# A change to a kernel

A Trainium2 kernel in raw Bass. Each change is traced through the code before it is run; then its result is given, and at the end why.

## The inputs

From the reference program:

~~~python
D_MODEL = 1024
BATCH = 1
SEQ = 512
DEPTH = 2
DEC_BATCH = 8
DEC_SEQ = 8
PAST_LEN = 4096
PAGE_SIZE = 128
N_MIXERS = 2
N_A_LAYERS = (DEPTH + 1) // 2
N_B_LAYERS = DEPTH // 2
CHUNK = 128
D_GMLP = 3 * D_MODEL
G_A = 8
GW_A = D_GMLP // G_A
D_RNN = D_MODEL
H_B = 8
BW_B = D_RNN // H_B
CONV_W = 4
LRU_C = 8.0
D_FF = ((8 * D_MODEL + 3 * 256 - 1) // (3 * 256)) * 256
EPS = 1e-6
kernel_name = "hybrid_gmlp_rglru_decode_step"
_drawn_inputs = setup_inputs
def setup_inputs(seed: int = 0) -> dict:
    key = jax.random.key(seed)
    ks = jax.random.split(key, 24)
    f32 = jnp.float32
    nrm = lambda k, shape, scale: jax.random.normal(k, shape, f32) * scale
    u = jax.random.uniform(ks[20], (N_B_LAYERS, D_RNN), f32, 0.9, 0.999)
    s = u ** (1.0 / LRU_C)
    return {
        "x_prompt": nrm(ks[0], (BATCH, SEQ, D_MODEL), 1.0),
        "x_sample": nrm(ks[1], (DEC_BATCH, DEC_SEQ, D_MODEL), 1.0),
        "state_conv": nrm(ks[2], (N_B_LAYERS, DEC_BATCH, CONV_W - 1, D_RNN), 1.0),
        "state_h": nrm(ks[3], (N_B_LAYERS, DEC_BATCH, D_RNN), 1.0),
        "norm_gains": 1.0 + nrm(ks[4], (DEPTH, 4, D_MODEL), 0.02),
        "gm_w_in": nrm(ks[5], (N_A_LAYERS, D_MODEL, 2 * D_GMLP), D_MODEL ** -0.5),
        "gm_b_in": nrm(ks[6], (N_A_LAYERS, 2 * D_GMLP), 0.02),
        "gm_ln_g": 1.0 + nrm(ks[7], (N_A_LAYERS, D_GMLP), 0.02),
        "gm_ln_b": nrm(ks[8], (N_A_LAYERS, D_GMLP), 0.02),
        "gm_w_s": nrm(ks[9], (N_A_LAYERS, G_A, CHUNK, CHUNK), CHUNK ** -0.5),
        "gm_b_s": 1.0 + nrm(ks[10], (N_A_LAYERS, G_A, CHUNK), 0.02),
        "gm_w_out": nrm(ks[11], (N_A_LAYERS, D_GMLP, D_MODEL), D_GMLP ** -0.5),
        "rg_w_in": nrm(ks[12], (N_B_LAYERS, D_MODEL, 2 * D_RNN), D_MODEL ** -0.5),
        "rg_conv_w": nrm(ks[13], (N_B_LAYERS, CONV_W, D_RNN), CONV_W ** -0.5),
        "rg_conv_b": nrm(ks[14], (N_B_LAYERS, D_RNN), 0.02),
        "rg_w_a": nrm(ks[15], (N_B_LAYERS, H_B, BW_B, BW_B), BW_B ** -0.5),
        "rg_b_a": nrm(ks[16], (N_B_LAYERS, H_B, BW_B), 0.02),
        "rg_w_x": nrm(ks[17], (N_B_LAYERS, H_B, BW_B, BW_B), BW_B ** -0.5),
        "rg_b_x": nrm(ks[18], (N_B_LAYERS, H_B, BW_B), 0.02),
        "rg_lambda": jnp.log(s) - jnp.log1p(-s),
        "rg_w_out": nrm(ks[19], (N_B_LAYERS, D_RNN, D_MODEL), D_RNN ** -0.5),
        "ffn_w_in": nrm(ks[21], (DEPTH, D_MODEL, 2 * D_FF), D_MODEL ** -0.5),
        "ffn_w_out": nrm(ks[22], (DEPTH, D_FF, D_MODEL), D_FF ** -0.5),
    }
def setup_inputs(seed=0):
    import zlib
    import numpy as np
    out = dict(_drawn_inputs(seed))
    spreads = {}
    factors = {'gm_ln_g': 2.826, 'gm_ln_b': 2.882, 'gm_b_s': 3.103, 'rg_b_a': 8.0, 'rg_b_x': 7.645}
    for name, (base, spread) in spreads.items():
        noise = np.random.default_rng([zlib.crc32(name.encode()), seed]).standard_normal(out[name].shape)
        drawn = base * np.exp(spread * noise) if base else spread * noise
        out[name] = __import__('jax').numpy.asarray(drawn.astype(out[name].dtype))
    for name, factor in factors.items():
        out[name] = (out[name] * factor).astype(out[name].dtype)
    return out
~~~

## The kernel

This version passes the check below. Parts that the changes do not touch are left out, as marked.

~~~python
from contextlib import ExitStack
import concourse.bass as bass
from concourse import mybir
F32 = mybir.dt.float32
F32R = mybir.dt.float32r
ALU = mybir.AluOpType
ACT = mybir.ActivationFunctionType
P = 128
EPS = 1e-6
BANK = 512
def plan(D, DG, DFF):
    counts = [("V", DG // 384 * 4), ("U", DG // P), ("GO", 2 * (DG // 256)), ("FI0", 2 * DFF // P),
              ("FO0", 2 * 12), ("RI", 2 * D // P), ("RO", 2 * (D // 256)), ("FI1", 2 * DFF // P),
              ("FO1", 2 * 12)]
    base, slots = {}, []
    for name, n in counts:
        base[name] = len(slots)
# ... lines 18 to 21 left out
def trunk_kernel(nc, x_prompt, x_sample, state_conv, state_h, norm_gains,
# ... lines 23 to 26 left out
    _, T, D = x_prompt.shape
    NB, NS, _ = x_sample.shape
    TS = NB * NS
    TT = T + TS
    HT = TT // 2
    KD = D // P
    DG = gm_w_out.shape[1]
    DFF = ffn_w_out.shape[1]
    GRP = gm_w_s.shape[1]
    GW = DG // GRP
    FG = GW // P
    KF = DFF // P
    CW = rg_conv_w.shape[1]
    NC = T // P
    NT = NC + 1
    assert TS == 64 and D == 1024 and GW == 384 and KF == 22 and CW == 4
# ... lines 43 to 48 stand in the diff
        def sb(name, shape, dt=F32):
            return ctx.enter_context(nc.sbuf_tensor(name, shape, dt))
        def sem(name):
            return ctx.enter_context(nc.semaphore(name))
        xT = sb("xT", [P, KD, TT])
        hh = sb("hh", [P, KD, TT], F32R)
        hl = sb("hl", [P, KD, TT], F32R)
# ... lines 56 to 60 left out
        whi = sb("whi", [P, 4, 1024], F32R)
        wlo = sb("wlo", [P, 4, 1024], F32R)
        acc = sb("acc", [P, NT * P])
        tmp = sb("tmp", [P, 3, TT])
        rb = sb("rb", [P, TT])
        par = sb("par", [P, 152])
        hist = sb("hist", [P, KD, 32])
        ident = sb("ident", [P, P])
        ones = sb("ones", [P, P])
# ... lines 70 to 73 left out
        stats = sb("stats", [P, NT, GRP, 6])
        mv = sb("mv", [P, NT, 2])
        lnr = sb("lnr", [P, NT])
# ... lines 77 to 92 stand in the diff
            return ap2.unsqueeze(2).to_broadcast([ap2.shape[0], ap2.shape[1], n])
        def halves(ap2):
            return ap2.rearrange("p (h n) -> p h n", h=2)
        def pair(m, lo=0, hi=HT):
# ... lines 97 to 99 left out
        def yt(k):
            return yb[:, bass.ds(k * TT, TT)]
# ... lines 102 to 104 left out
        xin = [wide[0:(P if c < NC else TS), c * D:(c + 1) * D] for c in range(NT)]
# ... lines 106 to 123 left out
        def xbt(h):
            return wide[:, h * XB:h * XB + TT]
        def xc(h):
            return wide[:, XC0 + h * TT:XC0 + (h + 1) * TT]
# ... lines 128 to 131 left out
        def gain(layer, i, k):
            c = (layer * 4 + i) * KD + k
            return par[:, c:c + 1]
# ... lines 135 to 137 left out
        lo_ready = sem("weights_lo_ready")
        unit_done = sem("unit_done")
        pair_free = [sem(f"pair_free{m}") for m in range(4)]
        h_pair_used = sem("h_pair_used")
        a_hi = sem("wide_hi_ready")
        a_lo = sem("wide_lo_ready")
        h_hi = sem("h_hi_ready")
        h_lo = sem("h_lo_ready")
# ... lines 146 to 151 stand in the diff
        lnrow_landed = [sem("lnrow_landed0"), sem("lnrow_landed1")]
        v_stored = [sem("v_stored0"), sem("v_stored1")]
# ... lines 154 to 158 left out
        x_turned, x_ready = sem("x_turned"), sem("x_ready")
        ws_masked, ws_turned, ws_ready = sem("ws_masked"), sem("ws_turned"), sem("ws_ready")
        sq_ready, sq_added = sem("squares_ready"), sem("squares_added")
        tok_done, std_ready, diag_ready = sem("tok_done"), sem("std_ready"), sem("diag_ready")
        rtok_ready = sem("rtok_ready")
        bc_done, rb_ready = sem("bc_done"), sem("rb_ready")
        v_tile_done, z_evicted, z_act = sem("v_tile_done"), sem("z_evicted"), sem("z_activated")
        z_stats, var_ready, lnstd_ready, ln_ready = sem("z_stats"), sem("var_ready"), sem("lnstd_ready"), sem("lnr_ready")
        ln_half, ln_done = sem("ln_half"), sem("ln_done")
        mix_done = sem("mix_done")
# ... lines 169 to 175 stand in the diff
        hb_ready = sem("half_bias_ready")
# ... lines 177 to 189 stand in the diff
        for name, add in (("U", (GRP, GRP, GRP, DG // P)), ("GO", (2,) * 4), ("FI0", (KF // 2,) * 4),
                          ("FO0", (2,) * 4), ("RI", (8,) * 4), ("RO", (2,) * 4), ("FI1", (KF // 2,) * 4),
                          ("FO1", (2,) * 4)):
            free0[name] = list(count)
# ... lines 194 to 199 stand in the diff
        KO = {"GO": DG // P, "FO0": KF, "RO": KD, "FO1": KF}
        def out_units(name):
            k = KO[name]
# ... lines 203 to 223 stand in the diff
            sp.dma_start(brow, gm_b_in[0, DG:2 * DG].partition_broadcast(P)).then_inc(brow_landed, 16)
            for j, (v, r) in enumerate(((rg_conv_w[0], 32), (rg_conv_b, 8), (rg_b_a[0], 8), (rg_b_x[0], 8), (rg_lambda, 8))):
                at = (0, 32, 40, 48, 56)[j]
                src = v if j in (2, 3) else v.rearrange("w (k p) -> (w k) p", p=P)
                sp.dma_start(praw2[at:at + r], src).then_inc(par2_landed, 16)
            sp.dma_start(sraw[0:24], state_conv[0].rearrange("b w d -> (b w) d")).then_inc(par2_landed, 16)
            sp.dma_start(sraw[24:32], state_h[0]).then_inc(par2_landed, 16)
            sp.dma_start(wraw, gm_w_s[0].rearrange("g t s -> t g s")).then_inc(ws_landed, 16)
            sp.dma_start(bsrow[:, :, :], gm_b_s[0].partition_broadcast(P)).then_inc(bs_landed, 16)
# ... lines 233 to 239 stand in the diff
                                 rows(wv, 2 * P * j, 2, c0, GW)).then_inc(landed[slot(4 + j)], 16)
# ... lines 241 to 247 stand in the diff
                                     rows(w, 0, KD, cols[c], P)).then_inc(landed[slot(first + c)], 16)
            def out_phase(name, w):
                units = out_units(name)
# ... lines 251 to 257 stand in the diff
                                     rows(w, k * P, nk, c0, 4 * P)).then_inc(landed[slot(first + j)], 16)
# ... lines 259 to 273 left out
            sp.wait_ge(so_copied, 1)
            st = wide[0:36, NT * D:(NT + 1) * D]
            sp.dma_start(p_conv[0, 0], st[0:3]).then_inc(out_stored, 16)
# ... lines 277 to 287 stand in the diff
        def _(pe):
            def mm(out, w, x, start, stop):
                return pe.matmul(out, w, x, start=start, stop=stop)
            def three(m, hi_w, lo_w, k, first, last):
                a, b = ps[:, 2 * m, 0:HT], ps[:, 2 * m + 1, 0:HT]
                mm(a, hi_w, hh[:, k, 0:HT], first, False)
                mm(b, hi_w, hh[:, k, HT:TT], first, False)
                mm(a, hi_w, hl[:, k, 0:HT], False, False)
                mm(b, hi_w, hl[:, k, HT:TT], False, False)
# ... lines 297 to 324 stand in the diff
                    pe.wait_ge(lo_ready, i * 4 + (n + 1))
# ... lines 326 to 335 stand in the diff
                                pe.wait_ge(z_evicted, i * NT + (NT * (g - 1) + t + 1))
                            r = P if t < NC else TS
# ... lines 338 to 340 left out
                            mm(o, hl[:, k, c], wh, False, False)
                            last = mm(o, hh[:, k, c], wl, False, k == KD - 1)
# ... lines 343 to 351 stand in the diff
            for g in range(GRP):
                at = 4 * BANK + BANK + g * P if g < 4 else 6 * BANK + g * P - 4 * P
                if g == 4:
                    pe.wait_ge(rb_ready, 1)
# ... lines 356 to 405 left out
            def out_phase(name):
# ... lines 407 to 438 stand in the diff
                        if k == KD - 1:
                            last.then_inc(unit_done, 1)
# ... lines 441 to 469 left out
            first_tiles("RI")
            f0 = free0["RI"]
            for u in range(4, 9):
                tile_unit(base["RI"] + u, u % 4, f0[u % 4] + u // 4, False)
# ... lines 474 to 485 left out
                tile_unit(base["RI"] + u, e % 4, f0[e % 4] + e // 4, u == 15)
# ... lines 487 to 489 left out
            out_phase("FO1")
            for k in range(KD):
# ... lines 492 to 519 stand in the diff
                    if base[name] <= n < base[name] + 24 and (n - base[name]) % 12 >= 10:
                        return 512
# ... lines 522 to 538 stand in the diff
                return wide[:, k * TT:(k + nk) * TT]
            def wide_hi(name, s):
                units = out_units(name)
                j = s % len(units)
                k, nk = units[j]
# ... lines 544 to 549 left out
                at = 2 * (j % 4)
                act.activation(hh[:, at:at + nk, :].rearrange("p k n -> p (k n)"), source(name, k, nk),
                               ACT.Copy).then_inc(a_hi, 1)
            act.wait_ge(par1_turned, 1)
            act.activation(par[:, 0:88], ps[:, 0, 0:88], ACT.Copy).then_inc(par1_ready, 1)
            split_hi(0, 2 * GW)
# ... lines 556 to 562 stand in the diff
            split_hi(3, 2 * GW)
            act.wait_ge(consts, 3)
            std_of(0)
            def v_gelu(g, i=0):
                for t in range(NT):
                    act.wait_ge(z_evicted, i * NT + (NT * g + t + 1))
# ... lines 569 to 608 left out
            def out_phase(name):
                units = out_units(name)
                per, q = len(units), NORM[name]
                for s in range(2 * per):
# ... lines 613 to 617 left out
                    if s % per == per - 1:
                        G = s // per
# ... lines 620 to 622 left out
                        for m in range(4):
# ... lines 624 to 643 stand in the diff
            def silu(name, i, c):
                act.wait_ge(pair_free[c], i + (free0[name][c] + 1))
# ... lines 646 to 668 left out
            first_tiles("RI", 1, 0)
# ... lines 670 to 677 left out
            act.wait_ge(sp_ready, 1)
            for h in range(KD):
                e = 9 + h
                act.wait_ge(gates_done, h + 1)
# ... lines 682 to 689 stand in the diff
                act.activation(halves(xbt(h)), pair(e % 4), ACT.Tanh, scale=0.5, bias=hbx[:, h:h + 1])\
# ... lines 691 to 700 stand in the diff
                y_gelu(v, 24 + v)
            out_phase("RO")
            ffn_in("FI1", 1, "FO1")
# ... lines 704 to 709 stand in the diff
                s = slot(n)
                dve.wait_ge(hi_ready, i * per + (n + 1))
                dve.tensor_tensor(wlo[:, s, 0:width], stage[:, s, 0:width], whi[:, s, 0:width].bitcast(F32),
                                  ALU.subtract).then_inc(lo_ready, 1)
            def width_of(n):
                for name in ("FO0", "FO1"):
# ... lines 716 to 729 stand in the diff
                dve.wait_ge(rtok_ready, q + 1)
                dve.tensor_tensor(diag.rearrange("p (c t) -> p c t", c=NT),
                                  ident[:, :].unsqueeze(1).to_broadcast([P, NT, P]),
                                  bc3(rtok[:, :], P), ALU.mult).then_inc(diag_ready, 1)
# ... lines 734 to 737 left out
            def wide_lo(name, s):
                units = out_units(name)
                j = s % len(units)
                k, nk = units[j]
                at = 2 * (j % 4)
                src0 = (GATE0 if name == "RO" else 0) + k * TT
                dve.wait_ge(a_hi, AB[name] + s + 1)
# ... lines 745 to 755 stand in the diff
                if k + 1 < KD:
                    x_tile(k + 1)
                if k < 2:
                    split_lo(k, 2 * GW)
                h_low(k, 0, 0, 0)
                add_squares(0, k)
                if k == 4:
                    split_lo(2, 2 * GW)
            split_lo(3, 2 * GW)
            diag_of(0)
            def v_evict(g, i=0):
                for t in range(NT):
                    if t < NC:
                        dve.wait_ge(v_tile_done, i * NC + (NC * g + t + 1))
# ... lines 770 to 787 left out
            def softplus():
# ... lines 789 to 803 left out
                step(dve.tensor_scalar(w[1], w[4], 2.0 / 19, None, ALU.mult))
                for odd in range(17, 1, -2):
# ... lines 806 to 812 stand in the diff
            split_lo(5, 2 * GW)
# ... lines 814 to 877 left out
            for x in (DG // P - 2, DG // P - 1):
# ... lines 879 to 885 stand in the diff
                        split_lo(n + 2, width_of(n + 2))
                    if s + 2 < 2 * per:
                        wide_lo(name, s + 2)
                    if s % per == per - 1:
# ... lines 890 to 909 stand in the diff
            def ffn_evict(name, i, c, gated0, first=False):
                n = base[name] + c
                dve.wait_ge(unit_done, i * 4 + (n + 1))
# ... lines 913 to 938 left out
            first_tiles("RI", (0, 3), 1, 0)
            n0, f0 = base["RI"], free0["RI"]
            def conv(u):
                dve.wait_ge(tap0, u + 1)
                xs = xc(u)[:, T:TT].rearrange("p (b t) -> p b t", b=NB)
                for w in range(1, CW):
# ... lines 945 to 950 left out
                        dve.wait_ge(tap_chain, 5 * u + 2 * w - 2)
# ... lines 952 to 964 stand in the diff
            def y_evict(v, e):
                dve.wait_ge(unit_done, n0 + 8 + v + 1)
# ... lines 967 to 984 left out
            for h in range(KD):
                e = 9 + KD + h
                dve.wait_ge(pair_free[e % 4], f0[e % 4] + e // 4 + 1)
# ... lines 988 to 1000 stand in the diff
            out_phase("RO")
# ... lines 1002 to 1013 stand in the diff
            pool.wait_ge(consts, 1)
            pool.affine_select(out=ident[:, :], in_=ident[:, :], compare_op=ALU.not_equal, fill=1.0,
                               base=0, pattern=[[-1, P]], channel_multiplier=1).then_inc(consts, 1)
# ... lines 1017 to 1046 left out
                    gate_u(c, i)
            with pool.Fori(0, GRP // 2 - 1) as i:
# ... lines 1049 to 1055 stand in the diff
                with pool.Fori(0, KF // 2) as i:
                    for c in range(2):
                        pool.wait_ge(f_act, i * 2 + (KF * layer + c + 1))
# ... lines 1059 to 1092 left out
            with_root(1)
            for h in range(KD):
# ... lines 1095 to 1106 stand in the diff
                if h:
                    gate_h(h - 1)
# ... lines 1109 to 1115 stand in the diff
        "ffn_w_in", "ffn_w_out"]
def kernel(**inputs):
# ... lines 1118 to 1122 left out
    B, T, D = shape["x_prompt"]
    NBS, TSS, _ = shape["x_sample"]
    L, _, W, _ = shape["state_conv"]
# ... lines 1126 to 1138 left out
~~~

## The check

Each version is built for the chip and then run in the instruction-level simulator with its race detector on. The run must end, and the outputs must be finite and agree with the reference within bounds. A version can fail by a data race, a semaphore race, a deadlock, NaN or inf, wrong values, a read of memory that it has not written, or a refusal by the build. The simulator fills memory that was never written with NaN and refuses most reads of bytes that still belong to an earlier tile.

## Change 1, to the kernel above

~~~diff
--- before.py
+++ after.py
@@ -43,6 +43,8 @@
     base, slot_of = plan(D, DG, DFF)
     def slot(n):
         return slot_of[n]
+    def slot_free(n):
+        return n - 2 if base["U"] <= n < base["GO"] + 3 else n - 3
     def landings(n):
         return sum(s == slot_of[n] for s in slot_of[:n + 1])
     with ExitStack() as ctx:
@@ -77,16 +79,19 @@
         std = sb("std", [P, NT])
         rtok = sb("rtok", [P, NT])
         epsc = sb("epsc", [P, 1])
+        std_early = sb("std_early", [P, 1])
         sout = sb("sout", [P, KD, 36])
         hba = sb("hba", [P, KD])
         hbx = sb("hbx", [P, KD])
         sp2 = sb("sp2", [P, KD])
+        spm4 = sb("spm4", [P, KD])
         spw = sb("spw", [P, 5, KD])
         s8 = sb("s8", [P, 2, NB])
         ps = ctx.enter_context(nc.psum_tensor("ps", [P, 8, BANK], F32))
         wideA = wide[:, :]
         psf = ps[:, :, :].rearrange("p b n -> p (b n)")
-        TOK = ps[:, 7, 64:64 + NT]
+        def TOK(q):
+            return ps[:, 0, HT:HT + NT] if q % 2 else ps[:, 7, HT:HT + NT]
         BC = psf[:, 6 * BANK:6 * BANK + TT]
         diag = tmp[:, :, :].rearrange("p a n -> p (a n)")[:, 0:NT * P]
         def bc3(ap2, n):
@@ -146,6 +151,7 @@
         par1_landed = sem("par1_landed")
         par2_landed = sem("par2_landed")
         x_landed = sem("x_landed")
+        xs_landed = sem("x_sample_landed")
         ws_landed = sem("ws_landed")
         brow_landed = sem("brow_landed")
         bs_landed = sem("bs_landed")
@@ -169,7 +175,7 @@
         u_act = sem("u_activated")
         gated = sem("gated")
         y_tile_done, y_sq = sem("y_tile_done"), sem("y_squared")
-        t_ready, res_ready = sem("t_ready"), sem("residual_ready")
+        t_ready, x0_ready, res_ready = sem("t_ready"), sem("residual0_ready"), sem("residual_ready")
         f_act = sem("g_activated")
         ffn_gated = sem("ffn_gated")
         sp_chain, sp_exp, sp_ready = sem("sp_chain"), sem("sp_exp"), sem("sp_ready")
@@ -177,13 +183,15 @@
         pads_ready = sem("pads_ready")
         tap0, tap_chain, conv_done, tails = sem("tap0"), sem("tap_chain"), sem("conv_done"), sem("tails_saved")
         t2_ready, p1_ready = sem("t2_ready"), sem("p1_ready")
-        sqrt_ready, onep, rec_ready = sem("sqrt_ready"), sem("onep_ready"), sem("rec_ready")
+        a_ready, sqrt_ready = sem("a_ready"), sem("sqrt_ready")
         p1s_ready, b_ready, seq_ready = sem("p1s_ready"), sem("b_ready"), sem("sequences_ready")
         pool_chain = sem("pool_chain")
         scanned, rg_gated = sem("scanned"), sem("rg_gated")
         y_act = sem("y_activated")
         gates_done = sem("gates_done")
-        out_turned, out_copied, out_stored = sem("out_turned"), sem("out_copied"), sem("out_stored")
+        x_last = [sem("x_last_even"), sem("x_last_odd")]
+        out_turned, out_stored = sem("out_turned"), sem("out_stored")
+        out_act, out_dve = sem("out_copied_by_act"), sem("out_copied_by_dve")
         so_turned, so_copied = sem("so_turned"), sem("so_copied")
         free0 = {}
         count = [0, 0, 0, 0]
@@ -194,6 +202,7 @@
             count = [a + b for a, b in zip(count, add)]
         free0["END"] = list(count)
         NORM = {"V": 0, "GO": 1, "FI0": 2, "FO0": 3, "RI": 4, "RO": 5, "FI1": 6, "FO1": 7}
+        pair3_used = {1: free0["FI0"][3], 3: free0["RI"][3], 5: free0["FI1"][3], 7: free0["END"][3]}
         HSET = {"V": 0, "FI0": 1, "RI": 2, "FI1": 3}
         USED = {"GO": 0, "FO0": 1, "RO": 2, "FO1": 3}
         AB = {"GO": 0, "FO0": 24, "RO": 48, "FO1": 56}
@@ -203,21 +212,29 @@
             if k % 4 == 0:
                 return [(j, 2) for j in range(0, k, 2)]
             return [(j, 2) for j in range(0, k - 2, 2)] + [(k - 2, 1), (k - 1, 1)]
+        OUT_BANK = [0, 1, 2, 3, 6, 4, 5, 7, 0, 1]
+        def out_by_act(b):
+            return b < NT or b % 2 == 1
+        def out_tile(b):
+            hf, c = divmod(b, NT)
+            return xin[c][:, hf * 4 * P:(hf + 1) * 4 * P]
+        def out_bank(b):
+            return ps[0:P if b % NT < NC else TS, OUT_BANK[b], :]
         block = ctx.enter_context(nc.Block())
         @block.sync
         def _(sp):
             def load(n, src, width, shape, i=0, per=0):
                 dst = stage[:, slot(n), 0:width].rearrange("p (k c) -> p k c", c=shape)
-                if per or n >= 3:
-                    sp.wait_ge(lo_ready, i * per + (n - 2))
+                if n >= 4:
+                    sp.wait_ge(lo_ready, i * per + slot_free(n))
                 sp.dma_start(dst, src).then_inc(landed[slot(n)], 16)
             def rows(w, r0, nk, c0, width):
                 return w[r0:r0 + nk * P, bass.ds(c0, width)].rearrange("(k p) c -> p k c", p=P)
             sp.dma_start(praw1[0:64], norm_gains.rearrange("l i (k p) -> (l i k) p", p=P)).then_inc(par1_landed, 16)
             sp.dma_start(praw1[64:88], gm_b_in[0, 0:DG].rearrange("(k p) -> k p", p=P)).then_inc(par1_landed, 16)
+            sp.dma_start(xin[NC], x_sample.rearrange("b t d -> (b t) d")).then_inc(xs_landed, 16)
             for c in range(NC):
                 sp.dma_start(xin[c], x_prompt[0, c * P:(c + 1) * P, :]).then_inc(x_landed, 16)
-            sp.dma_start(xin[NC], x_sample.rearrange("b t d -> (b t) d")).then_inc(x_landed, 16)
             wv = gm_w_in[0]
             for n in range(3):
                 load(n, rows(wv, 2 * P * n, 2, DG, GW), 2 * GW, GW)
@@ -233,7 +250,7 @@
             load(3, rows(wv, 2 * P * 3, 2, DG, GW), 2 * GW, GW)
             with sp.Fori(0, GRP - 1) as i:
                 c0 = sp.snap(i * GW + (DG + GW))
-                seen = [sp.snap(i * 4 + (4 + j - 2)) for j in range(4)]
+                seen = [sp.snap(i * 4 + slot_free(4 + j)) for j in range(4)]
                 for j in range(4):
                     sp.wait_ge(lo_ready, seen[j])
                     sp.dma_start(stage[:, slot(4 + j), 0:2 * GW].rearrange("p (k c) -> p k c", c=GW),
@@ -241,7 +258,7 @@
             def in_phase(first, w, col, iters, per):
                 with sp.Fori(0, iters) as i:
                     cols = [sp.snap(col(i, c)) for c in range(per)]
-                    seen = [sp.snap(i * per + (first + c - 2)) for c in range(per)]
+                    seen = [sp.snap(i * per + slot_free(first + c)) for c in range(per)]
                     for c in range(per):
                         sp.wait_ge(lo_ready, seen[c])
                         sp.dma_start(stage[:, slot(first + c), :].rearrange("p (k c) -> p k c", c=P),
@@ -251,7 +268,7 @@
                 first, per = base[name], len(units)
                 with sp.Fori(0, 2) as i:
                     c0 = sp.snap(i * (4 * P))
-                    seen = [sp.snap(i * per + (first + j - 2)) for j in range(per)]
+                    seen = [sp.snap(i * per + slot_free(first + j)) for j in range(per)]
                     for j, (k, nk) in enumerate(units):
                         sp.wait_ge(lo_ready, seen[j])
                         sp.dma_start(stage[:, slot(first + j), 0:nk * 4 * P].rearrange("p (k c) -> p k c", c=4 * P),
@@ -277,11 +294,13 @@
             sp.dma_start(s_conv[0].rearrange("b w d -> (b w) d"), st[3:27]).then_inc(out_stored, 16)
             sp.dma_start(p_h[0], st[27:28]).then_inc(out_stored, 16)
             sp.dma_start(s_h[0], st[28:36]).then_inc(out_stored, 16)
-            for c in range(NT):
-                sp.wait_ge(out_copied, (5 + c) if c < NC else 10)
+            for b in range(2 * NT):
+                hf, c = divmod(b, NT)
+                on_act = out_by_act(b)
+                sp.wait_ge(out_act if on_act else out_dve, sum(out_by_act(x) == on_act for x in range(b + 1)))
                 dst = y_prompt[0, c * P:(c + 1) * P, :] if c < NC else y_sample.rearrange("b t d -> (b t) d")
-                sp.dma_start(dst, xin[c]).then_inc(out_stored, 16)
-            sp.wait_ge(out_stored, 16 * (4 + NT))
+                sp.dma_start(dst[:, hf * 4 * P:(hf + 1) * 4 * P], out_tile(b)).then_inc(out_stored, 16)
+            sp.wait_ge(out_stored, 16 * (4 + 2 * NT))
             for b in range(2):
                 sp.wait_ge(v_stored[b], 16 * (GRP // 2))
         @block.tensor
@@ -297,28 +316,33 @@
                 mm(a, lo_w, hh[:, k, 0:HT], False, last)
                 return mm(b, lo_w, hh[:, k, HT:TT], False, last)
             def token_sums(q):
-                pe.wait_ge(sq_added, 9 * (q + 1))
                 for c in range(NT):
-                    last = mm(TOK[:, c:c + 1], acc[:, c * P:(c + 1) * P], ones[:, 0:1], True, True)
+                    if c in (0, 2):
+                        pe.wait_ge(sq_added, 8 * q + (7 if c == 0 else 8))
+                    last = mm(TOK(q)[:, c:c + 1], acc[:, c * P:(c + 1) * P], ones[:, 0:1], True, True)
                 last.then_inc(tok_done, 1)
             def spread(q):
                 pe.wait_ge(diag_ready, q + 1)
-                for c in range(NT):
-                    r = P if c < NC else TS
-                    last = mm(BC[:, c * P:c * P + r], ones[0:r, :], diag[0:r, c * P:c * P + r], True, True)
-                last.then_inc(bc_done, 1)
+                if q % 2:
+                    pe.wait_ge(pair_free[3], pair3_used[q])
+                mm(BC[:, 0:T], ones[:, :], diag[:, 0:T], True, True)
+                mm(BC[:, T:TT], ones[0:TS, :], diag[0:TS, T:TT], True, True).then_inc(bc_done, 1)
             pe.wait_ge(consts, 3)
             pe.wait_ge(par1_landed, 32)
             pe.transpose(ps[:, 0, 0:88], praw1, ident[0:88, 0:88]).then_inc(par1_turned, 1)
-            pe.wait_ge(x_landed, 16 * NT)
+            pe.wait_ge(xs_landed, 16)
             for k in range(KD):
-                if k >= 3:
-                    pe.wait_ge(x_ready, k - 2)
-                for c in range(NT):
-                    r = P if c < NC else TS
-                    at = 2 * BANK * (1 + k % 3) + c * P
-                    last = pe.transpose(psf[:, at:at + r], xin[c][:, k * P:(k + 1) * P], ident[0:r, 0:r])
+                last = pe.transpose(ps[:, 7, k * TS:(k + 1) * TS], xin[NC][:, k * P:(k + 1) * P], ident[0:TS, 0:TS])
+            last.then_inc(x_turned, 1)
+            pe.wait_ge(x_landed, 16 * NC)
+            def turn_x(k):
+                if k >= 2:
+                    pe.wait_ge(x_ready, k)
+                for c in range(NC):
+                    last = pe.transpose(ps[:, 5 + k % 2, c * P:(c + 1) * P], xin[c][:, k * P:(k + 1) * P], ident[:, :])
                 last.then_inc(x_turned, 1)
+            turn_x(0)
+            turn_x(1)
             def v_group(g, first, i=0):
                 for j in range(4):
                     n = 4 * g + j
@@ -326,10 +350,14 @@
                     for kk in range(2):
                         k = 2 * j + kk
                         if first:
+                            if k and k + 1 < KD:
+                                turn_x(k + 1)
                             pe.wait_ge(h_lo, k + 1)
                         wh = whi[:, slot(n), kk * GW:(kk + 1) * GW]
                         wl = wlo[:, slot(n), kk * GW:(kk + 1) * GW]
                         for t in range(NT):
+                            if k == KD - 1 and first and t == 3:
+                                token_sums(0)
                             if k == 0 and first and t == 0:
                                 pe.wait_ge(par1_ready, 1)
                             if k == 0 and not first:
@@ -343,9 +371,7 @@
                             if k == KD - 1 and t < NC:
                                 last.then_inc(v_tile_done, 1)
                     last.then_inc(unit_done, 1)
-            pe.wait_ge(x_ready, KD)
             v_group(0, True)
-            token_sums(0)
             v_group(1, False)
             spread(0)
             pe.wait_ge(ws_masked, 1)
@@ -407,32 +433,48 @@
                 units = out_units(name)
                 first, per = base[name], len(units)
                 with pe.Fori(0, 2) as i:
-                    for j, (k0, nk) in enumerate(units):
-                        n = first + j
-                        pe.wait_ge(lo_ready, i * per + (n + 1))
+                    def part(j, kk, m):
+                        k, at = units[j][0] + kk, kk * 4 * P + m * P
+                        return three(m, whi[:, slot(first + j), at:at + P], wlo[:, slot(first + j), at:at + P],
+                                     2 * (j % 4) + kk, k == 0, k == KO[name] - 1)
+                    for j in range(per - 2):
+                        pe.wait_ge(lo_ready, i * per + (first + j + 1))
                         pe.wait_ge(a_lo, i * per + (AB[name] + j + 1))
-                        for kk in range(nk):
-                            k = k0 + kk
+                        for kk in range(units[j][1]):
                             for m in range(4):
-                                if k == 0:
+                                if j == 0 and kk == 0:
                                     pe.wait_ge(pair_free[m], i + free0[name][m])
-                                at = kk * 4 * P + m * P
-                                last = three(m, whi[:, slot(n), at:at + P], wlo[:, slot(n), at:at + P],
-                                             2 * (j % 4) + kk, k == 0, k == KO[name] - 1)
-                                if k == KO[name] - 1 and m < 3:
-                                    last.then_inc(y_tile_done, 1)
+                                last = part(j, kk, m)
                         last.then_inc(unit_done, 1)
+                    pe.wait_ge(lo_ready, i * per + (first + per))
+                    pe.wait_ge(a_lo, i * per + (AB[name] + per))
+                    for m in range(4):
+                        for j in (per - 2, per - 1):
+                            for kk in range(units[j][1]):
+                                last = part(j, kk, m)
+                            if m == 3:
+                                last.then_inc(unit_done, 1)
+                        if m < 3:
+                            last.then_inc(y_tile_done, 1)
                 token_sums(NORM[name])
                 spread(NORM[name])
             def first_tiles(name):
                 n, q, h0 = base[name], NORM[name], KD * HSET[name]
+                def part(m, k):
+                    return three(m, whi[:, slot(n + m), k * P:(k + 1) * P], wlo[:, slot(n + m), k * P:(k + 1) * P],
+                                 k, k == 0, k == KD - 1)
+                pe.wait_ge(h_hi, h0 + 1)
                 for m in range(3):
                     pe.wait_ge(lo_ready, n + m + 1)
                     pe.wait_ge(pair_free[m], free0[name][m])
-                def part(m, k):
-                    return three(m, whi[:, slot(n + m), k * P:(k + 1) * P], wlo[:, slot(n + m), k * P:(k + 1) * P],
-                                 k, k == 0, k == KD - 1)
-                for k in range(KD):
+                    for w in (whi, wlo):
+                        for j in range(2):
+                            mm(ps[:, 2 * m + j, 0:HT], w[:, slot(n + m), 0:P], hh[:, 0, j * HT:(j + 1) * HT], w is whi, False)
+                pe.wait_ge(h_lo, h0 + 1)
+                for m in range(3):
+                    for j in range(2):
+                        mm(ps[:, 2 * m + j, 0:HT], whi[:, slot(n + m), 0:P], hl[:, 0, j * HT:(j + 1) * HT], False, False)
+                for k in range(1, KD):
                     pe.wait_ge(h_lo, h0 + k + 1)
                     for m in range(2):
                         last = part(m, k)
@@ -492,28 +534,24 @@
                 last = pe.transpose(ps[0:36, 4 + k // 4, (k % 4) * P:(k % 4 + 1) * P], sout[:, k, :], ident[:, :])
             last.then_inc(so_turned, 1)
             for k in range(KD):
-                pe.wait_ge(res_ready, KD * 3 + k + 1)
+                pe.wait_ge(x_last[k % 2], k // 2 + 1)
                 if k == 4:
                     pe.wait_ge(so_copied, 1)
-                for c in range(NC):
-                    last = pe.transpose(ps[:, c + 4 * (k // 4), (k % 4) * P:(k % 4 + 1) * P],
-                                        xT[:, k, c * P:(c + 1) * P], ident[:, :])
+                    pe.wait_ge(out_act, 2)
+                for c in range(NT):
+                    r = P if c < NC else TS
+                    last = pe.transpose(out_bank(c + NT * (k // 4))[:, (k % 4) * P:(k % 4 + 1) * P],
+                                        xT[:, k, c * P:c * P + r], ident[:, :])
                     if k % 4 == 3:
                         last.then_inc(out_turned, 1)
-            for hf in range(2):
-                pe.wait_ge(out_copied, 4 * hf + 1)
-                for k in range(4 * hf, 4 * hf + 4):
-                    last = pe.transpose(ps[0:TS, 4 * hf, (k % 4) * P:(k % 4 + 1) * P],
-                                        xT[:, k, T:TT], ident[:, :])
-                last.then_inc(out_turned, 1)
         @block.scalar
         def _(act):
             def split_hi(n, width=1024, i=0, per=0):
                 s = slot(n)
                 turns = {0: 0, 4: 1, 6: 2}[per]
                 act.wait_ge(landed[s], i * (16 * turns) + 16 * landings(n))
-                if per or n >= 3:
-                    act.wait_ge(unit_done, i * per + (n - 2))
+                if n >= 4:
+                    act.wait_ge(unit_done, i * per + slot_free(n))
                 act.activation(whi[:, s, 0:width], stage[:, s, 0:width], ACT.Copy).then_inc(hi_ready, 1)
             def width_of(n):
                 for name in ("FO0", "FO1"):
@@ -522,17 +560,22 @@
                 return 1024
             def std_of(q):
                 act.wait_ge(tok_done, q + 1)
-                act.activation(std[:, :], TOK, ACT.Sqrt, scale=1.0 / D, bias=epsc[:, 0:1]).then_inc(std_ready, 1)
+                act.activation(std[:, :], TOK(q), ACT.Sqrt, scale=1.0 / D, bias=epsc[:, 0:1]).then_inc(std_ready, 1)
             def rb_of(q):
                 act.wait_ge(bc_done, q + 1)
                 act.activation(rb[:, :], BC, ACT.Copy).then_inc(rb_ready, 1)
             def square(q, r, src):
-                if r >= 3:
-                    act.wait_ge(sq_added, 9 * q + r - 1)
-                act.activation(tmp[:, r % 3, :], src, ACT.Square).then_inc(sq_ready, 1)
+                if r >= 4:
+                    act.wait_ge(sq_added, 8 * q + r - 3)
+                dst = tmp[:, r % 3, :] if r else acc[:, 0:TT]
+                if r < KD - 1:
+                    act.activation(halves(dst), src(0, 2), ACT.Square).then_inc(sq_ready, 1)
+                else:
+                    for j in range(2):
+                        act.activation(halves(dst)[:, j:j + 1, :], src(j, j + 1), ACT.Square).then_inc(sq_ready, 1)
             def h_tile(q, k, layer, i):
                 act.activation(hh[:, k, :], xT[:, k, :], ACT.Copy, scale=gain(layer, i, k)).then_inc(h_hi, 1)
-                square(q, k, xT[:, k, :])
+                square(q, k, lambda lo, hi: halves(xT[:, k, :])[:, lo:hi, :])
             def source(name, k, nk):
                 if name == "RO":
                     return wide[:, GATE0 + k * TT:GATE0 + (k + nk) * TT]
@@ -556,7 +599,7 @@
             split_hi(1, 2 * GW)
             act.wait_ge(par1_ready, 1)
             for k in range(KD):
-                act.wait_ge(x_ready, k + 1)
+                act.wait_ge(x_ready, k + 2)
                 h_tile(0, k, 0, 0)
                 if k == 4:
                     split_hi(2, 2 * GW)
@@ -624,20 +667,23 @@
                             if m < 3:
                                 act.wait_ge(y_tile_done, 6 * USED[name] + 3 * G + m + 1)
                             else:
+                                if G:
+                                    act.activation(std_early[:, :], epsc[:, :], ACT.Sqrt)
                                 act.wait_ge(unit_done, n + 1)
+                            square(q, 4 * G + m, lambda lo, hi: ps[:, 2 * m + lo:2 * m + hi, 0:HT])
                             act.activation(halves(yt(4 * G + m)), pair(m), ACT.Copy).then_inc(pair_free[m], 1)
-                        for m in range(4):
-                            act.wait_ge(pair_free[m], free0[name][m] + G + 1)
-                            square(q, 4 * G + m, yt(4 * G + m))
                 std_of(q)
+                if base[name] + 2 * per < base["END"]:
+                    split_hi(base[name] + 2 * per + 2)
                 rb_of(q)
             def first_tiles(name, layer, i):
                 q, n = NORM[name], base[name]
                 for k in range(KD):
-                    act.wait_ge(res_ready, KD * (HSET[name] - 1) + k + 1)
+                    if k == 0:
+                        act.wait_ge(x0_ready, HSET[name])
+                    else:
+                        act.wait_ge(res_ready, (KD - 1) * (HSET[name] - 1) + k)
                     h_tile(q, k, layer, i)
-                    if k == 1:
-                        split_hi(n + 2)
                 std_of(q)
                 split_hi(n + 3)
                 rb_of(q)
@@ -682,8 +728,6 @@
                 act.activation(halves(yt(h)), pair(e % 4), ACT.Tanh, scale=0.5, bias=hba[:, h:h + 1])\
                    .then_inc(pair_free[e % 4], 1)
             for h in range(KD):
-                act.wait_ge(pair_free[(9 + h) % 4], f0[(9 + h) % 4] + (9 + h) // 4 + 1)
-                act.activation(yt(h), yt(h), ACT.Tanh, scale=sp2[:, h:h + 1], bias=sp2[:, h:h + 1]).then_inc(t2_ready, 1)
                 e = 9 + KD + h
                 act.wait_ge(gates_done, KD + h + 1)
                 act.wait_ge(tails, h + 1)
@@ -691,10 +735,17 @@
                    .then_inc(pair_free[e % 4], 1)
             for h in range(KD):
                 act.wait_ge(p1_ready, h + 1)
+                act.wait_ge(pair_free[(9 + h) % 4], f0[(9 + h) % 4] + (9 + h) // 4 + 1)
+                act.activation(xc(h), yt(h), ACT.Tanh, scale=sp2[:, h:h + 1], bias=sp2[:, h:h + 1]).then_inc(t2_ready, 1)
+                act.activation(yt(h), yt(h), ACT.Exp, scale=spm4[:, h:h + 1], bias=spm4[:, h:h + 1]).then_inc(a_ready, 1)
+                if h == 3:
+                    split_hi(n0 + 8 + 1 + 2)
+            for h in range(KD):
                 act.wait_ge(t2_ready, h + 1)
-                act.activation(xc(h), yt(h), ACT.Sqrt).then_inc(sqrt_ready, 1)
+                act.activation(xc(h), xc(h), ACT.Sqrt, scale=0.25).then_inc(sqrt_ready, 1)
             for v in range(1, KD):
-                split_hi(n0 + 8 + v + 2)
+                if v > 1:
+                    split_hi(n0 + 8 + v + 2)
                 if v == KD - 1:
                     wide_hi("RO", 0)
                     wide_hi("RO", 1)
@@ -704,6 +755,10 @@
             out_phase("FO1")
             act.wait_ge(so_turned, 1)
             act.activation(wide[0:36, NT * D:(NT + 1) * D], psf[0:36, 4 * BANK:6 * BANK], ACT.Copy).then_inc(so_copied, 1)
+            for b in range(2 * NT):
+                if out_by_act(b):
+                    act.wait_ge(out_turned, b + 1)
+                    act.activation(out_tile(b), out_bank(b), ACT.Copy).then_inc(out_act, 1)
         @block.vector
         def _(dve):
             def split_lo(n, width=1024, i=0, per=0):
@@ -716,14 +771,15 @@
                     if base[name] <= n < base[name] + 24 and (n - base[name]) % 12 >= 10:
                         return 512
                 return 1024
-            def clear_sums(q):
-                if q:
-                    dve.wait_ge(tok_done, q)
-                dve.memset(acc[:, :], 0.0).then_inc(sq_added, 1)
             def add_squares(q, r):
-                dve.wait_ge(sq_ready, 8 * q + r + 1)
-                dve.wait_ge(sq_added, 9 * q + r + 1)
-                dve.tensor_tensor(acc[:, 0:TT], acc[:, 0:TT], tmp[:, r % 3, :], ALU.add).then_inc(sq_added, 1)
+                if r == 0:
+                    return
+                if r >= 2:
+                    dve.wait_ge(sq_added, 8 * q + r - 1)
+                parts = [(0, TT)] if r < KD - 1 else [(0, HT), (HT, TT)]
+                for j, (lo, hi) in enumerate(parts):
+                    dve.wait_ge(sq_ready, 9 * q + r + j + 1)
+                    dve.tensor_tensor(acc[:, lo:hi], acc[:, lo:hi], tmp[:, r % 3, lo:hi], ALU.add).then_inc(sq_added, 1)
             def diag_of(q):
                 dve.wait_ge(std_ready, q + 1)
                 dve.reciprocal(rtok[:, :], std[:, :]).then_inc(rtok_ready, 1)
@@ -745,11 +801,12 @@
                 dve.tensor_tensor(hl[:, at:at + nk, :].rearrange("p k n -> p (k n)"), wide[:, src0:src0 + nk * TT],
                                   hh[:, at:at + nk, :].rearrange("p k n -> p (k n)").bitcast(F32),
                                   ALU.subtract).then_inc(a_lo, 1)
-            clear_sums(0)
+            dve.memset(acc[:, TT:NT * P], 0.0)
+            dve.wait_ge(x_turned, 1)
+            dve.tensor_copy(xT[:, :, T:TT], ps[:, 7, :].rearrange("p (k n) -> p k n", k=KD)).then_inc(x_ready, 1)
             def x_tile(k):
-                dve.wait_ge(x_turned, k + 1)
-                at = 2 * BANK * (1 + k % 3)
-                dve.tensor_copy(xT[:, k, :], psf[:, at:at + TT]).then_inc(x_ready, 1)
+                dve.wait_ge(x_turned, k + 2)
+                dve.tensor_copy(xT[:, k, 0:T], ps[:, 5 + k % 2, :]).then_inc(x_ready, 1)
             x_tile(0)
             dve.wait_ge(par1_ready, 1)
             for k in range(KD):
@@ -806,7 +863,8 @@
                     step(dve.scalar_tensor_tensor(w[1], w[1], 2.0 / odd, w[4], ALU.add, ALU.mult))
                 step(dve.scalar_tensor_tensor(w[1], w[1], 2.0, w[3], ALU.add, ALU.mult))
                 step(dve.scalar_tensor_tensor(w[2], w[0], 0.0, w[1], ALU.max, ALU.add))
-                dve.tensor_scalar(sp2[:, :], w[2], 2.0, None, ALU.mult).then_inc(sp_ready, 1)
+                dve.tensor_scalar(sp2[:, :], w[2], 2.0, None, ALU.mult)
+                dve.tensor_scalar(spm4[:, :], w[2], -4.0, None, ALU.mult).then_inc(sp_ready, 1)
                 dve.tensor_scalar(hba[:, :], par[:, BA0:BA0 + KD], 0.5, None, ALU.mult)
                 dve.tensor_scalar(hbx[:, :], par[:, BX0:BX0 + KD], 0.5, None, ALU.mult).then_inc(hb_ready, 1)
             split_lo(4, 2 * GW)
@@ -879,7 +937,6 @@
                 mix_evict(x, x, x // FG)
             def out_phase(name):
                 per, q = len(out_units(name)), NORM[name]
-                clear_sums(q)
                 for s in range(2 * per):
                     n = base[name] + s
                     if n + 2 < base["END"]:
@@ -890,20 +947,24 @@
                         for m in range(4):
                             add_squares(q, 4 * (s // per) + m)
                 diag_of(q)
-                dve.wait_ge(rb_ready, q + 1)
-            def normed(k, layer, i):
-                dve.scalar_tensor_tensor(yt(k), yt(k), gain(layer, i, k), rb[:, :], ALU.mult, ALU.mult).then_inc(t_ready, 1)
+                if base[name] + 2 * per < base["END"]:
+                    split_lo(base[name] + 2 * per + 2)
+            def normed(q, k, layer, i, last=False):
+                if k < 2:
+                    dve.wait_ge(rb_ready if k else bc_done, q + 1)
+                dve.scalar_tensor_tensor(yt(k), yt(k), gain(layer, i, k), rb[:, :] if k else BC, ALU.mult, ALU.mult)\
+                   .then_inc(t_ready, 1)
+                if k == 0 or last and k % 2 == 0:
+                    dve.wait_ge(t_ready, KD * (q // 2) + k + 1)
+                    dve.tensor_tensor(xT[:, k, :], xT[:, k, :], yt(k), ALU.add).then_inc(x_last[0] if last else x0_ready, 1)
             def first_tiles(name, post, layer, i):
                 q, n = NORM[name], base[name]
-                normed(0, *post)
-                clear_sums(q)
+                normed(q - 1, 0, *post)
                 for k in range(KD):
                     if k + 1 < KD:
-                        normed(k + 1, *post)
+                        normed(q - 1, k + 1, *post)
                     h_low(k, q, layer, i)
                     add_squares(q, k)
-                    if k == 1:
-                        split_lo(n + 2)
                 diag_of(q)
                 split_lo(n + 3)
                 dve.wait_ge(rb_ready, q + 1)
@@ -952,13 +1013,9 @@
                     dve.scalar_tensor_tensor(xs, xb_s(u)[:, :, w:w + NS], tap, xs, ALU.mult, ALU.add)\
                        .then_inc(tap_chain if w < CW - 1 else conv_done, 1)
             def head(h):
-                dve.wait_ge(sqrt_ready, h + 1)
-                dve.tensor_scalar(yt(h), yt(h), 1.0, None, ALU.add).then_inc(onep, 1)
-                dve.wait_ge(onep, h + 1)
-                dve.reciprocal(yt(h), yt(h)).then_inc(rec_ready, 1)
-                dve.wait_ge(rec_ready, h + 1)
+                dve.wait_ge(a_ready, h + 1)
                 dve.wait_ge(p1s_ready, h + 1)
-                dve.tensor_tensor(xbt(h), xbt(h), yt(h), ALU.mult).then_inc(b_ready, 1)
+                dve.scalar_tensor_tensor(xbt(h), yt(h), 1.0, xbt(h), ALU.add, ALU.mult).then_inc(b_ready, 1)
             def scan(h):
                 dve.wait_ge(seq_ready, h + 1)
                 dve.tensor_tensor_scan(xc(h), yt(h), xbt(h), 0.0, ALU.mult, ALU.add).then_inc(scanned, 1)
@@ -988,13 +1045,15 @@
                 dve.scalar_tensor_tensor(xbt(h), xbt(h), 1.0, xc(h), ALU.add, ALU.mult).then_inc(p1_ready, 1)
             for v in range(1, KD):
                 split_lo(n0 + 8 + v + 2)
-                head(v - 1)
-                if v >= 2:
-                    scan(v - 2)
                 if v == KD - 1:
+                    head(KD - 2)
                     wide_lo("RO", 0)
                     wide_lo("RO", 1)
                 y_evict(v, 24 + v)
+                if v < KD - 1:
+                    head(v - 1)
+                if v >= 2:
+                    scan(v - 2)
             head(KD - 1)
             scan(KD - 2)
             scan(KD - 1)
@@ -1002,12 +1061,11 @@
             ffn_in("FI1", (1, 1), 1, "FO1")
             out_phase("FO1")
             for k in range(KD):
-                normed(k, 1, 3)
-            for b in range(10):
-                dve.wait_ge(out_turned, b + 1)
-                c, hf = (b % 4, b // 4) if b < 8 else (NC, b - 8)
-                r = P if c < NC else TS
-                dve.tensor_copy(xin[c][:, 512 * hf:512 * hf + 512], ps[0:r, (c % 4) + 4 * hf, :]).then_inc(out_copied, 1)
+                normed(NORM["FO1"], k, 1, 3, last=True)
+            for b in range(2 * NT):
+                if not out_by_act(b):
+                    dve.wait_ge(out_turned, b + 1)
+                    dve.tensor_copy(out_tile(b), out_bank(b)).then_inc(out_dve, 1)
         @block.gpsimd
         def _(pool):
             pool.memset(ident[:, :], 0.0).then_inc(consts, 1)
@@ -1049,7 +1107,7 @@
                 u_body(i)
             u_body(GRP // 2 - 1, last=True)
             def residual(n):
-                for k in range(KD):
+                for k in range(1, KD):
                     pool.wait_ge(t_ready, KD * n + k + 1)
                     pool.tensor_tensor(xT[:, k, :], xT[:, k, :], yt(k), ALU.add).then_inc(res_ready, 1)
             def ffn_gate(name, layer):
@@ -1095,12 +1153,10 @@
                 pool.wait_ge(b_ready, h + 1)
                 a0 = yt(h)[:, T:TT].rearrange("p (b t) -> p b t", b=NB)[:, :, 0]
                 b0 = xbt(h)[:, T:TT].rearrange("p (b t) -> p b t", b=NB)[:, :, 0]
-                pool.tensor_scalar(yt(h), yt(h), 2.0, -1.0, ALU.mult, ALU.add).then_inc(pool_chain, 1)
-                pool.wait_ge(pool_chain, 3 * h + 1)
                 pool.tensor_tensor(s8[:, h % 2, :], a0, hist[:, h, 24:32], ALU.mult).then_inc(pool_chain, 1)
-                pool.wait_ge(pool_chain, 3 * h + 2)
+                pool.wait_ge(pool_chain, 2 * h + 1)
                 pool.tensor_tensor(b0, b0, s8[:, h % 2, :], ALU.add).then_inc(pool_chain, 1)
-                pool.wait_ge(pool_chain, 3 * h + 3)
+                pool.wait_ge(pool_chain, 2 * h + 2)
                 pool.memset(a0, 0.0).then_inc(seq_ready, 1)
                 if h + 2 < KD:
                     with_root(h + 2)
@@ -1109,7 +1165,9 @@
             gate_h(KD - 1)
             residual(2)
             ffn_gate("FI1", 1)
-            residual(3)
+            for k in range(1, KD, 2):
+                pool.wait_ge(t_ready, KD * 3 + k + 1)
+                pool.tensor_tensor(xT[:, k, :], xT[:, k, :], yt(k), ALU.add).then_inc(x_last[1], 1)
 _INS = ["x_prompt", "x_sample", "state_conv", "state_h", "norm_gains",
         "gm_w_in", "gm_b_in", "gm_ln_g", "gm_ln_b", "gm_w_s", "gm_b_s", "gm_w_out",
         "rg_w_in", "rg_conv_w", "rg_conv_b", "rg_w_a", "rg_b_a", "rg_w_x", "rg_b_x", "rg_lambda", "rg_w_out",
~~~

### Trace

1. Hunks in order.
 - `slot_free(n)`: n-2 or n-3; used by the stage loads and by `split_hi`.
 - New `std_early`, `spm4`; `TOK(q)` in bank 7 or bank 0, columns 288:293.
 - New semaphores `xs_landed`, `x0_ready`, `a_ready`, `x_last`, `out_act`, `out_dve`; `onep` and `rec_ready` are gone.
 - `pair3_used`, `OUT_BANK`, output helpers; sp loads and ten half-row stores.
 - PE: `token_sums` in two waits, `spread` in two matmuls, x transposes moved to banks 5, 6, 7 and partly into `v_group`, out-phase tail by pair, `first_tiles` split, final transposes.
 - ACT: `square` writes acc for r=0 and halves for r=7; squares read PSUM; tanh/exp/sqrt chain; output copies.
 - DVE: `clear_sums` gone, `add_squares` recounted, sample copy, `x_tile`, `normed` with a direct `BC` read, `head`, output copies.
 - Pool: residual from k=1, `pool_chain` two per head, last residual on odd k.

2. Square counts. `square` increments `sq_ready` once for r=0..6 and twice for r=7, nine per q; `add_squares` waits for 9q+r+j+1. `sq_added` rises once for r=1..6 and twice for r=7, eight per q. `square(4)` overwrites `tmp[1]` and waits for 8q+1, the value after r=1 was added; `square(7)` waits for 8q+4, after r=4. `square(3)` takes `tmp[0]`, unused by r=0. `token_sums` waits for 8q+7 for c=0,1 (columns 0:256, inside HT=288) and 8q+8 from c=2 (256:384). These agree.

3. Is the acc write by ACT ordered after the PE reads of the previous q? `std_of(q-1)` waits for `tok_done`, earlier on the ACT queue. The tail 576:640 is cleared by the first DVE memset, ahead of every DVE add that the PE waits for. Closed for the printed lines.

4. Initial sample tile. PE writes bank 7 columns 0:512 (8 tiles of 64) and raises `x_turned` to 1. DVE waits for 1, copies to `xT[:, :, T:TT]`, `x_ready`=1. `x_tile(k)` waits for `x_turned` k+2 and makes `x_ready` k+2. `turn_x(k)` for k>=2 waits for `x_ready` k, the value after tile k-2 released bank 5+k%2. `h_tile` waits for k+2. The values are consistent.

5. Is the interleaving in `v_group(0, True)` free of a cycle? Before it, PE issues `turn_x(0)` and `turn_x(1)`, so `x_turned` reaches 3. In the j loop, the line `pe.wait_ge(lo_ready, i * 4 + (n + 1))` stands before `for kk in range(2)`, and the new `turn_x(k + 1)` stands inside that kk loop. On the DVE side, each trip begins `if k + 1 < KD: x_tile(k + 1)`, then `if k < 2: split_lo(k, ...)`, then `h_low`, `add_squares`, and `if k == 4: split_lo(2, ...)`.

6. First trips. DVE k=0: `x_tile(1)` needs 3, present; `split_lo(0)` gives `lo_ready` 1; `h_low(0)` gives `h_lo` 1. PE j=0, n=0 passes `lo_ready` 1, does k=0, then at k=1 issues `turn_x(2)` (`x_turned` 4) before the wait for `h_lo` 2. DVE k=1: `x_tile(2)` needs 4, present; `split_lo(1)` gives 2; `h_low(1)`. PE j=1 passes `lo_ready` 2, k=2 issues `turn_x(3)` (5), k=3 issues `turn_x(4)` (6). DVE k=2 passes `x_tile(3)` at 5, DVE k=3 passes `x_tile(4)` at 6 and gives `h_lo` 4, so PE finishes k=3.

7. Middle trip. PE j=2, n=2 now waits for `lo_ready` >= 3. The third increment comes from `split_lo(2)`, at the end of DVE trip k=4. DVE trip k=4 begins with `x_tile(5)`, which waits for `x_turned` >= 7. The seventh increment is `turn_x(5)`, issued by PE at k=4, that is in j=2 after the `lo_ready` >= 3 wait. PE has issued only turns 0 to 4, plus the sample, so `x_turned` stands at 6.

8. Can another instruction supply either increment? `x_turned` is raised only by the sample transpose and `turn_x`; every `turn_x` not yet issued lies later on the PE queue. `lo_ready` is raised by `split_lo`; the DVE calls so far are 0 and 1, and `split_lo(2)` follows the blocked `x_tile(5)`. ACT does reach `split_hi(2)` after `h_tile(4)`, since `x_ready` is 6 there, but that only raises `hi_ready`. ACT then stalls at `h_tile(5)`, needing `x_ready` 7. PE and DVE wait on each other. In the old order all eight x transposes were issued before `v_group`, with waits on `x_ready` only, so this edge is new.

9. A reordering escape? The Trainium skill's tensor engine page gives the PE only an LDWEIGHTS pull-ahead, and matmuls stay in program order, so `turn_x(5)` does not pass the wait; its page on PSUM makes the VectorE queue strict FIFO.

10. Remaining places, briefly. `normed` k=0 waits for `bc_done` and reads `BC` in banks 6 and 7, while `rb_of` on ACT waits for the same value and reads the same banks. The skill's PSUM page counts two engines reading one bank and quadrant as a collision. That is a possible fault, but it lies at q=1, far after the stall. `x0_ready` reaches 1, 2, 3 for HSET 1, 2, 3, and `res_ready` advances seven per phase, matching `(KD - 1) * (HSET - 1) + k`. `x_last` gets four increments on each parity, matching `k // 2 + 1`. `pool_chain` is two increments per head before the `seq_ready` one, matching 2h+1 and 2h+2.

11. Weighing: the PE wait for `lo_ready` 3 against the DVE wait for `x_turned` 7 is certain on every schedule and occurs in the first V group, before the possible bank conflict on `BC`. The forecast is that the run stops there with no progress.

Verdict before the run: it deadlocks (chance of passing: 3 in 100).

### Result

The version deadlocked.

~~~text
DeadlockException: Deadlock detected!
simulate(): machine quiescent with 15 timeline(s) still parked — deadlock:
  Core 0: DVE waits for PE, PE waits for DVE.
  The program has branches, so an instruction said to be still to come may never run.
  Core 0: DVE is stuck at I-8290 (TensorCopy, kernel.py:809): x_turned (Sem134) is 6 and must be >= 7.
~~~

## Trying a fix

Steps 5 to 8 found this: DVE at `x_tile(5)` sees `x_turned` 6, needs 7, because `turn_x(5)` follows PE's `lo_ready` 3 wait. `turn_x(7)` repeats it; both turns go earlier. Separately, final transposes into bank 6 need `rb_ready` 8, since `x_last` omits `rb_of(7)`.

~~~diff
--- before.py
+++ after.py
@@ -347,9 +347,11 @@
                 for j in range(4):
                     n = 4 * g + j
+                    if first and j:
+                        turn_x(2 * j + 1)
                     pe.wait_ge(lo_ready, i * 4 + (n + 1))
                     for kk in range(2):
                         k = 2 * j + kk
                         if first:
-                            if k and k + 1 < KD:
+                            if kk and k + 1 < KD:
                                 turn_x(k + 1)
                             pe.wait_ge(h_lo, k + 1)
@@ -534,4 +536,5 @@
                 last = pe.transpose(ps[0:36, 4 + k // 4, (k % 4) * P:(k % 4 + 1) * P], sout[:, k, :], ident[:, :])
             last.then_inc(so_turned, 1)
+            pe.wait_ge(rb_ready, NORM["FO1"] + 1)
             for k in range(KD):
                 pe.wait_ge(x_last[k % 2], k // 2 + 1)
~~~

`turn_x(5)` needs `x_ready` 5 and `turn_x(7)` needs 7, both supplied before DVE blocks, so the weight splits can follow. The turns stay in order, and `x_turned` still reaches 9. `rb_of` supplies `rb_ready` 8 before ACT waits for `so_turned`, so the added wait closes no cycle. The remaining risk is a hidden fault in later phases, such as the two reads of `BC` or the changed root chain. A pass is more likely than not. Chance of passing: 77 in 100.

The patched version failed with a data race.

~~~text
PsumBankConflict: PSUM bank conflict (core 0): Activation READ(ps) and the earlier DVE READ(ps) both use PSUM bank 6, partitions 0-31, and nothing orders them: the earlier instruction is DVE instruction #406 and engine Activation is only synchronized with DVE instructions through #404. Two engines may not access one 2048-byte PSUM bank within the same 32-partition quadrant at the same time, reads included and whether or not their bytes overlap (here partitions 0-127 on DVE and 0-127 on Activation): the bank is one single-ported RAM per partition and the hardware does not arbitrate. On trn2 the NEFF runs to completion and NRT reports TRAINIUM_NC_ERROR_TYPE_PSUM_COLLISION (NRT_EXEC_COMPLETED_WITH_ERR, code 1004), a colliding read can return corrupted data and a colliding Activation or DVE write is mostly dropped; measured for every pairing of a PE write, an Activation read or write and a DVE read or write in one block, clean across quadrants and across banks. Order the two with a semaphore wait, or put them on different banks. (neuron-cc's scheduler fences such pairs, in a pass concour
~~~

### A second try, on top of the first

The deadlock is gone and another fault that it hid now shows, the one that step 10 held possible; the first cause held. The message, cut at its end, puts an Activation read and the earlier DVE read #406 on PSUM bank 6, with Activation ordered only through DVE #404. `BC` spans banks 6 and 7. At odd q, `normed(q, 0, ...)` reads `BC` after `bc_done`, and `rb_of(q)` waits for the same count. The change's `rb[:, :] if k else BC`, with `rb_ready if k else bc_done`, set this off. One read must wait for the other. Letting `rb_of` wait for the `t_ready` increment of `normed` k=0, value `KD * (q // 2) + 1`, keeps the direct read. One edit covers q = 1, 3, 5, 7.

~~~diff
--- before.py
+++ after.py
@@ -567,4 +567,6 @@
             def rb_of(q):
                 act.wait_ge(bc_done, q + 1)
+                if q % 2:
+                    act.wait_ge(t_ready, KD * (q // 2) + 1)
                 act.activation(rb[:, :], BC, ACT.Copy).then_inc(rb_ready, 1)
             def square(q, r, src):
~~~

The waits are for `t_ready` 1, 9, 17 and 25, each raised by `normed` k=0, which needs only `bc_done`. DVE's earlier `split_lo` is fed by a `split_hi` that ACT issues before `rb_of`, so no cycle arises. Only k=1 onward waits for `rb_ready`, and even q has no direct read. What remains is a hidden conflict or a wrong count in the later phases, above all the recurrent head and left-out lines. Chance of passing: 80 in 100.

The patched version passed the check.

The passing run confirms the patch as a whole; no chip ran it. It cures both faults. The added PE wait for `rb_ready` 8 was never tested alone, and `turn_x(3)` moves although its wait closed no cycle. The last patch gives up the overlap of the two `BC` reads. "Only k=1 onward waits for `rb_ready`" is too wide: `first_tiles` and PE also wait for it.

## Why change 1 failed

The rule comes from the code: each engine runs its own stream in order, so a transpose placed behind a wait cannot supply the increment that leads to that wait's end. Before the change all x transposes stood before `v_group` and, once the constants and x had landed, waited on `x_ready` only. A chip would hang too (not run).

The second fault falls under the rule of the Trainium skill's PSUM page: two engines must not use one bank and quadrant at the same time, reads included. The removed line `dve.wait_ge(rb_ready, q + 1)` at the end of the DVE `out_phase` used to protect it. DVE then read `rb` in place of `BC`. That same line also kept the final transposes behind ACT's last read of `BC`.

The trace in hindsight. The forecast was right. Steps 5 to 8 decided it, and their counts hold. Step 6 rests on a left-out line for the `h_lo` increment of `h_low`, which the message's value 6 supports. The result settles the doubt of step 9. Step 10's second fault was not reached in the failing run; the first try's run reported it. The patched version lacks it, because `rb_of` waits on odd q until the DVE read of `BC` is done. Step 10 did not look at the first transposes into bank 6 at the end, which `x_last` alone does not hold behind `rb_of(7)`.

To carry over. When producer instructions are moved later on their queue, check every wait that now precedes them: its increment must not depend, directly or through another engine's queue, on the moved instruction.
